# A change to a kernel

A Trainium2 kernel in raw Bass. Each change is traced through the code before it is run; then its result is given, and at the end why.

## The inputs

From the reference program:

~~~python
D_MODEL = 1024
BATCH = 1
SEQ = 1024
DEPTH = 1
DEC_BATCH = 8
DEC_SEQ = 1
PAST_LEN = 4096
PAGE_SIZE = 128
GLA_HEADS = 4
GLA_DK = 64
GLA_DV = 128
GLA_GATE_RANK = 16
GLA_GATE_TEMP = 16.0
GLA_CHUNK = 64
NSA_HEADS = 8
NSA_KV_HEADS = 2
NSA_GROUP = NSA_HEADS // NSA_KV_HEADS
NSA_HEAD_DIM = 64
CMP_LEN = 32
CMP_STRIDE = 16
CMP_HIDDEN = 128
SEL_BLOCK = 64
SEL_TOPK = 16
WINDOW = 512
NSA_QBLK = 64
D_FF = 4 * D_MODEL
EPS = 1e-6
NEG_SCORE = -1e9
FORCE_SCORE = 1e9
GLA_QK_W = GLA_HEADS * GLA_DK
GLA_V_W = GLA_HEADS * GLA_DV
NSA_Q_W = NSA_HEADS * NSA_HEAD_DIM
NSA_KV_W = NSA_KV_HEADS * NSA_HEAD_DIM
MIX_WIDTH = GLA_V_W + NSA_Q_W
IN_SIZES = (GLA_QK_W, GLA_QK_W, GLA_V_W, GLA_V_W, GLA_GATE_RANK, NSA_Q_W, 6 * NSA_KV_W, 3 * NSA_HEADS)
IN_WIDTH = 2 * GLA_QK_W + 2 * GLA_V_W + GLA_GATE_RANK + NSA_Q_W + 6 * NSA_KV_W + 3 * NSA_HEADS
kernel_name = 'hymba_gla_nsa_sandwich_decoder_step'
~~~

The reference program's inputs, by name, type and shape:

~~~text
x_prompt: float32 [1, 1024, 1024]
x_sample: float32 [8, 1, 1024]
cache_nsa_kv: float32 [1, 320, 128, 4, 2, 64]
state_nsa_win: float32 [1, 8, 512, 2, 2, 64]
state_gla: float32 [1, 8, 4, 64, 128]
page_table: int32 [8, 32]
norm_mix_pre: float32 [1, 1024]
norm_mix_post: float32 [1, 1024]
w_in: float32 [1, 1024, 2856]
w_gla_gate: float32 [1, 16, 256]
b_gla_gate: float32 [1, 256]
gla_norm: float32 [1, 128]
w_cmpk_1: float32 [1, 32, 64, 128]
pe_cmpk: float32 [1, 32, 64]
w_cmpk_2: float32 [1, 128, 64]
w_cmpv_1: float32 [1, 32, 64, 128]
pe_cmpv: float32 [1, 32, 64]
w_cmpv_2: float32 [1, 128, 64]
w_out: float32 [1, 1024, 1024]
norm_ffn_pre: float32 [1, 1024]
norm_ffn_post: float32 [1, 1024]
w_ff_up: float32 [1, 1024, 4096]
w_ff_down: float32 [1, 4096, 1024]
~~~

## The kernel

This version passes the check below. Parts that the changes do not touch are left out, as marked.

~~~python
from contextlib import ExitStack
import concourse.bass as bass
from concourse import mybir
FP32 = mybir.dt.float32
INT32 = mybir.dt.int32
ALU = mybir.AluOpType
ACT = mybir.ActivationFunctionType
AX = mybir.AxisListType
ds = bass.ds
D = 1024
T = 1024
B = 8
N = T + B
P = 128
KD = D // P
CH = N // 3
PAST = 4096
# ... lines 18 to 24 left out
CLEN, CSTR, CHID = 32, 16, 128
# ... lines 26 to 38 left out
NCS = (PAST + 1 - CLEN) // CSTR + 1
# ... lines 40 to 61 left out
    M.X = sb("X", [P, QT, D])
    M.hT = sb("hT", [P, KD, N])
    M.Zf = sb("Z", [P, 24 * N])
    M.Z = M.Zf[:, :].rearrange("p (a n) -> p a n", n=N)
    M.ring = sb("ring", [P, 4096])
    M.wt = M.ring[:, :].rearrange("p (s k c) -> p s k c", s=2, c=P)
    M.srow = sb("srow", [P, 4128])
    M.misc = sb("misc", [P, 2560])
    M.Xs = M.misc[0:B, 0:D]
    M.rows = M.srow[:, 0:2 * D].rearrange("p (a d) -> p a d", a=2)
    M.norm_steps = 0
    M.dense = None
    M.ident = sb("ident", [P, P])
    M.ones = sb("ones", [P, P])
    M.nw = sb("nw", [P, 2, KD])
    M.eps = sb("eps", [P, 1])
    M.one = sb("one", [P, 1])
    M.gn = sb("gn", [P, 1])
    M.bg = sb("bg", [P, 2])
    M.wg = sb("wg", [RANK, 256])
    M.gt = sb("gt", [P, QT, NGATE])
    M.sg = sb("sg", [B, 3, B])
    M.zs = sb("zs", [P, 22, B])
    M.pn = sb("pn", [1, 2 * H])
    M.pages = M.Z[:, Z_Q, 0:B * NPAGES].bitcast(INT32)
    M.idx = sb("idx", [P, B * 4], mybir.dt.uint32)
    M.pick = sb("pick", [P, 8], mybir.dt.uint32)
    M.PS = ctx.enter_context(nc.psum_tensor("PS", [P, 8, 512], FP32))
    M.wsm = M.Zf[:, 23 * N:23 * N + KD * (RANK + NGATE)].rearrange("p (k c) -> p k c", k=KD)
    M.mid_steps = 0
    M.sems = {}
# ... lines 93 to 96 left out
    M.sem = sem
    M.passing = []
    def sem_of_stage(name):
        M.sems[name] = nc.alloc_semaphore(name=name)
        M.passing.append(name)
        return M.sems[name]
    M.sem_of_stage = sem_of_stage
def end_of_stage(nc, M):
    nc.clear_and_free_semaphores([M.sems.pop(name) for name in M.passing])
    M.passing = []
# ... lines 107 to 146 left out
class Seven:
    def __init__(self, M, kinds, parts, sums, before=None):
# ... lines 149 to 152 left out
        self.last = self.opening = None
        self.s1, self.s2, self.s4 = (sums[:, i * 512:(i + 1) * 512].rearrange("p (k c) -> p k c", c=P) for i in range(3))
        self.base = dict(prod=0, act=0, dve=0, sums=0, load=[0, 0]) if before is None else before.end()
    def end(self):
        b, NP = self.base, len(self.kinds)
        return dict(prod=b["prod"] + 7 * NP, sums=b["sums"] + 4 * NP,
# ... lines 159 to 169 left out
    def wait_sums(self, eng, n, count):
        eng.wait_ge(self.sums_r, self.base["sums"] + 4 * n + count)
# ... lines 172 to 242 left out
        self.nc, self.M, self.use, self.front, self.back, self.early = nc, M, use, front, back, early
# ... lines 244 to 292 left out
        nc, M, n, t = self.nc, self.M, self.toks(i), self.order[i]
# ... lines 294 to 348 left out
def phase_norms(nc, M, A, O, block, norm, feed=None):
# ... lines 350 to 393 left out
    def _(pe):
        def turn_back(i):
# ... lines 396 to 407 left out
        for i in range(NT + PLAG):
            if front is not None and norm.early <= i < NT:
                norm.turn(pe, i)
            if back is not None and i >= PLAG:
                turn_back(i - PLAG)
# ... lines 413 to 415 left out
    def _(act):
        if use == 0:
            nc.scalar.activation(st[:, 1, NT - 1:NT], M.one[:, 0:1], ACT.Sqrt, scale=1.0)
        def diagonal(i):
# ... lines 420 to 423 left out
            nc.scalar.activation(diag[0:n, i % 2, 0:n], M.ident[0:n, 0:n], ACT.Copy, scale=st[0:n, 3, i:i + 1])\
# ... lines 425 to 486 left out
def sample_constants(M):
# ... lines 488 to 496 left out
    K.selr, K.cmpb, K.gsum = take(32), take(NCS), take(16, 16)
# ... lines 498 to 502 left out
    K.pm, K.c32, K.off, K.ptf = scratch[:, 177:178], scratch[:, 178:179], scratch[:, 179:180], scratch[:, 180:244]
    K.which = M.X[:, 7, 7972 - 7 * D:7980 - 7 * D]
    return K
def gate_seg(M, a, h, n=HN):
# ... lines 507 to 513 left out
def phase_project(nc, M, A, O):
# ... lines 515 to 527 left out
    M.pe = M.misc[:, 192:224].rearrange("p (v j) -> p v j", v=2)
    M.w2 = M.misc[:, 224:352].rearrange("p (v d) -> p v d", v=2)
    M.slope = M.misc[:, 608:616].rearrange("p (k g) -> p k g", k=KVH)
    M.qsc = M.misc[:, 616:620]
    M.nsl = M.misc[:, 620:628].rearrange("p (g k x) -> p g k x", g=G4, k=KVH)
    M.tri = M.misc[:, 628:756]
    M.eg = M.misc[:, 2400:2416].rearrange("p (b a) -> p b a", a=2)
    M.ends = M.misc[:, 2432:2464].rearrange("p (a c) -> p a c", a=2)
    M.state = Xf[:, 0:2048].rearrange("p (b a v) -> p b a v", b=B, a=2)
    M.w1 = M.ring[:, :].rearrange("p (v j f) -> p v j f", v=2, f=CHID)
# ... lines 538 to 569 left out
    with nc.Block() as block_:
        @block_.sync
        def _(sp):
            def store(t):
# ... lines 574 to 590 left out
            for n in range(2, NP):
                for t in in_slots(7 * (n - 2), 7 * (n - 1)):
                    store(t)
# ... lines 594 to 630 left out
        def _(pool):
# ... lines 632 to 641 left out
            def sample_numbers():
                for h in range(H):
                    pool.memset(M.slope[:, h // G4, h % G4:h % G4 + 1], 2.0 ** (-8.0 * (h + 1) / H)).then_inc(slr, 1)
                for r, pat, base, cm in ((K.post, [[1, 2], [0, 8], [4, 16]], 0, 0), (K.biasw, [[1, P]], 0, 0),
                                         (K.cmpb, [[CSTR, NCS]], CLEN - 1 - PAST, 0), (K.offrow, [[1, 4], [0, 8], [4, 4]], 0, 0),
# ... lines 647 to 723 left out
        def _(act):
            def kv_rows(t):
# ... lines 726 to 729 left out
                if s == 0:
# ... lines 731 to 733 left out
                    nc.scalar.activation(st[0:n, s, 0:512], M.PS[0:n, 4, :], ACT.Copy)
                    nc.scalar.activation(st[0:n, s, 512:768], M.PS[0:n, 5, 0:256], ACT.Copy).then_inc(rows[0], 1)
# ... lines 736 to 773 left out
            for n in range(NP):
                for e in range(7):
                    slot = 7 * n + e
                    if slot == 0:
                        act.wait_ge(small, 1)
                        for h in range(2):
                            nc.scalar.activation(M.Z[0:RANK + NGATE, Z_SM, h * HN:(h + 1) * HN]
                                                 .rearrange("p (c n) -> p c n", n=CW),
                                                 M.PS[64 * h:64 * h + RANK + NGATE, 4 + 2 * h:6 + 2 * h, 0:CW],
                                                 ACT.Copy).then_inc(smv, 1)
# ... lines 784 to 814 left out
                    if n < AT_Q:
                        nc.scalar.activation(out, bank_view(M, n, e), ACT.Copy).then_inc(st_.act, 1)
# ... lines 817 to 977 left out
def phase_mid(nc, M, A, O):
# ... lines 979 to 996 left out
    M.hb = M.misc[:, 604:606]
    M.kcT, M.vcp = M.misc[:, 0:NCP], M.misc[:, 64:64 + P]
# ... lines 999 to 1015 left out
    with nc.Block() as block:
# ... lines 1017 to 1076 left out
        def _(pe):
# ... lines 1078 to 1120 left out
            def outputs(t):
# ... lines 1122 to 1140 left out
            def turn_back(t):
# ... lines 1142 to 1174 left out
            for t in range(QT):
                if t >= 2:
                    turn_back(t - 2)
# ... lines 1178 to 1186 left out
                outputs(t)
            turn_back(QT - 2)
            pe.wait_ge(soe, 2)
            nc.tensor.matmul(M.PS[:, VT, 32:64], M.ones[:, :], sq32, start=True, stop=True).then_inc(so, 1)
            turn_back(QT - 1)
# ... lines 1192 to 1200 left out
        def _(act):
            def vk_new():
                act.wait_ge(vtd, 1)
                for a in range(2):
                    nc.scalar.activation(vr[a], M.PS[0:B, VT, 256 * a:256 * (a + 1)], ACT.Copy)
                nc.scalar.activation(kr, M.PS[0:B, KT, 0:256], ACT.Copy).then_inc(vke, 1)
            def vk(t):
# ... lines 1208 to 1210 left out
                nc.scalar.activation(vtk[:, t % 2], M.PS[:, VT, :].rearrange("p (a n) -> p a n", n=P), ACT.Copy)
                if t - 2 in CONV_AT:
                    v = CONV_AT.index(t - 2)
                    act.wait_ge(conv, v + 1)
                    nc.scalar.activation(hid[:, v, :, :].rearrange("p h n -> p (h n)"), M.PS[:, KT, 256:256 + 2 * NCP], ACT.Copy)
                    nc.scalar.activation(M.hb[:, v:v + 1], M.PS[:, KT, 256 + 2 * NCP:257 + 2 * NCP], ACT.Copy).then_inc(hbr, 1)
                nc.scalar.activation(kltk[:, t % 2], M.PS[:, KT, 0:256].rearrange("p (a n) -> p a n", n=P), ACT.Copy)\
                  .then_inc(vke, 1)
            def out(t):
# ... lines 1220 to 1222 left out
                nc.scalar.activation(Osb[:, t % 2].rearrange("p (q a) n -> p q (a n)", q=2), M.PS[:, OB:OB + 2, 0:256],
                                     ACT.Copy).then_inc(oev, 1)
# ... lines 1225 to 1235 left out
            for t in range(QT):
# ... lines 1237 to 1240 left out
                if t == QT - 1:
                    act.wait_ge(so, 1)
                    nc.scalar.activation(o32.rearrange("p (a q b) -> p q a b", a=2, q=2),
                                         M.PS[:, VT:VT + 2, 0:16].rearrange("p q (a b) -> p q a b", b=B), ACT.Copy)\
# ... lines 1245 to 1256 left out
            nc.scalar.activation(M.kcT, M.PS[:, OB, 0:NCP], ACT.Copy)
            nc.scalar.activation(M.vcp[0:NCP, :], M.PS[0:NCP, OB + 1, 0:P], ACT.Copy)
        @block.vector
        def _(dve):
# ... lines 1261 to 1294 left out
            def sums(t):
# ... lines 1296 to 1316 left out
            for t in range(QT):
# ... lines 1318 to 1326 left out
                sums(t)
# ... lines 1328 to 1370 left out
def phase_attend(nc, M, A, O, block):
    PW = T + RWIN + 64
    SEL0, WIN0, CMP0 = 0, T, T + RWIN
    CMP, SEL, WINB = 0, 1, 2
# ... lines 1375 to 1391 left out
    def chunks(n):
        qt, gp, j0, ls, lw = shape(n)
        out = [[(SEL, c // 512, c, min(512, ls - c))] for c in range(0, ls, 512)]
# ... lines 1395 to 1403 left out
    def pieces(n):
        qt, gp, j0, ls, lw = shape(n)
        return (SEL, SEL0, ls), (WINB, WIN0, lw), (CMP, CMP0, NCP)
    def tiles(n):
        qt, gp, j0, ls, lw = shape(n)
        return ([(SEL, SEL0 + c, P, c // P) for c in range(0, ls, P)]
# ... lines 1410 to 1417 left out
    M.all_groups, M.all_units, M.all_chunks = first_group[NSU], NSU, first_chunk[NSU]
# ... lines 1419 to 1471 left out
    def _(act):
        def exps(n, g, k):
# ... lines 1474 to 1483 left out
        def move(n, j):
# ... lines 1485 to 1488 left out
            nc.scalar.activation(ptile[gc % 4][0:w, :], M.PS[0:w, 4 + gc % 2, :], ACT.Copy).then_inc(moved[0], 1)
        def y_out(n):
            qt, gp = SU[n]
            act.wait_ge(pvg, first_group[n + 1])
            nc.scalar.activation(M.hT[:, 4 + 2 * gp:6 + 2 * gp, qt * P:(qt + 1) * P],
                                 M.PS[:, 6 + n % 2, 0:2 * P].rearrange("p (g n) -> p g n", g=2), ACT.Copy)\
              .then_inc(yev, 1)
        def weigh(n, g):
            m = 2 * n + g
            act.wait_ge(rcr, m + 1)
            for kvh, br, c, w in weighted(n, on_scalar=True):
                last = nc.scalar.activation(p_of(n, g, kvh)[:, c:c + w], p_of(n, g, kvh)[:, c:c + w], ACT.Copy,
                                            scale=rc[:, m % NSLOT, br, kvh:kvh + 1])
            last.then_inc(norma, 1)
        for n in range(-2, NSU):
            J = stages(n)
            for i in range(J):
# ... lines 1506 to 1512 left out
                for k in share(12, i, J):
                    if k < 6 and 0 <= n + 1 < NSU:
                        exps(n + 1, 1, k)
                    if k >= 6 and n + 2 < NSU:
                        exps(n + 2, 0, k - 6)
# ... lines 1518 to 1579 left out
    def _(pe):
# ... lines 1581 to 1611 left out
        def values(n, j):
# ... lines 1613 to 1623 left out
        for n in range(-2, NSU):
            J = stages(n)
            for i in range(J):
                for j in pair(n, i):
                    turn(n, j)
                for j in pair(n, i - 1):
                    values(n, j)
# ... lines 1631 to 1633 left out
            for j in pair(n, J - 1):
                values(n, j)
def phase_sample(nc, M, A, O, block_, norm):
    K, S = M.K, M.sem
    NG, NS, NPAIR, R, NT4 = 8, 4, B // 2, 16, 8
    EVENS, NODD = 128, NCS // 2
# ... lines 1640 to 1649 left out
    hid = M.srow[:, 512:512 + 4 * NCS].rearrange("p (v h n) -> p v h n", v=2, h=2)
# ... lines 1651 to 1653 left out
    kcT, kwT = Zf[:, 11008:11008 + NCS], Zf[:, 11264:11776]
    tab2 = M.srow[0:R, 3584:3844].rearrange("p (a j) -> p a j", a=NPAIR)
    tab1, pint, pflt = Zf[0:R, 10240:10305], Zf[0:R, 10308:10436].bitcast(INT32), Zf[0:R, 10436:10564]
    marks, places, pages_of = Zf[0:R, 10564:10629], Zf[0:R, 10632:10648], Zf[0:R, 10648:10664]
    tags, spread = Zf[0:R, 10664:10680], Zf[0:R, 10680:10744].rearrange("p (c s) -> p c s", c=4)
# ... lines 1659 to 1661 left out
    pcT = M.misc[:, 64:96].rearrange("p (n x) -> p n x", n=2)
    Sw = [M.misc[:, 352:481], M.misc[:, 606:735]]
    pc = M.misc[0:R, K.spare:K.spare + 256]
    imp = M.misc[0:R, K.spare + 256:K.spare + 256 + NSELS]
# ... lines 1666 to 1668 left out
    cmax, cneg, csum, crec, top, Mx = st[0:R, 28:29], st[0:R, 29:30], st[0:R, 30:31], st[0:R, 31:32], st[0:R, 32:40], st[0:2, 40:72]
    win = A["state_nsa_win"][0].rearrange("b (c p) w h d -> b w p c (h d)", p=P)
    def tail(p, at, n, rows=P):
        base = 20224 if p < NPAIR - 1 else 0
# ... lines 1673 to 1704 left out
    kwt, kwe, ws, wsv = S("kw_turned"), S("kw_moved"), S("win_scores"), S("win_scores_moved")
    epe, eact, edve = S("choice_on_tensor"), S("choice_on_scalar"), S("choice_on_vector")
# ... lines 1707 to 1712 left out
    CEX, PCV = range(1, 3)
    SNV, CMX, IMR, LST, PCG, IDX, SEL = range(1, 8)
# ... lines 1715 to 1718 left out
        return 6 * b + what
    def on_cmb(b, v, what):
        return 6 * b + 3 * v + what
    def choice_pe(p, what):
        return 5 * p + what
    def choice_act(p, what):
        return 2 * p + what
    def choice_dve(p, what):
        return 7 * p + what
    def on_pe(p, what):
        return 12 * p + what
    def on_act(p, what):
        return 8 * p + what
    def on_dve(p, what):
# ... lines 1733 to 1739 stand in the diff
    def sequences(tau, off):
        b = tau - off
        return b // 16 if b >= 0 and b % 16 == 0 and b // 16 < B else None
    def pairs(tau, off):
        b = sequences(tau, off)
        return b // 2 if b is not None and b % 2 == 1 else None
    def group(tau):
        b, i = divmod(tau, 16)
        return (b, i // 2) if i % 2 == 1 and b < B else None
    def mix_slot(s):
        n, i = divmod(s, 7)
        return n, st_mix.order(n)[i]
    def mix_bank(n, e):
        return 4 if e in (M5, M3) else bank_of(M, n, e)
# ... lines 1754 to 1760 left out
    def late_bank(p):
        return 5 if p < NPAIR - 1 else 7
# ... lines 1763 to 1765 left out
    def _(pool):
# ... lines 1767 to 1773 left out
        def pick(p, q):
            if q == 0:
                pool.wait_ge(edve, choice_dve(p, IDX))
# ... lines 1777 to 1788 left out
        pool.iota(tab2[:, :, 0:64].rearrange("p a (m e) -> p a m e", e=2), pattern=[[0, NPAIR], [2048, 32], [1025, 2]],
# ... lines 1790 to 1803 left out
        for tau in range(LAST):
            for q in range(4):
                if pairs(tau, PICK0 + 2 * q) is not None:
                    pick(pairs(tau, PICK0 + 2 * q), q)
# ... lines 1808 to 1811 left out
            for n in range(KD // 2):
                if tau == (136 if n == 0 else MIX0 + 12 + 14 * (n - 1)):
# ... lines 1814 to 1816 left out
    def _(sp):
        def window_rows(p):
            if p >= 1:
                sp.wait_ge(tpe, on_pe(p - 1, PV))
            if p == NPAIR - 1:
# ... lines 1822 to 1838 left out
            if kh == 0:
                gla = A["w_out"][0, 0:GH * DV].rearrange("(k p) c -> p k c", p=P)
                sp.dma_start(out_piece(i), gla[:, :, c]).then_inc(wol, 16)
                return
            nsa = A["w_out"][0, GH * DV:].rearrange("(q g d) c -> q d g c", q=KVH, d=HD)
            for q in range(KVH):
                sp.dma_start(out_piece(i)[q * HD:(q + 1) * HD], nsa[q, :, :, c]).then_inc(wol, 16)
        sp.wait_ge(S("pv_group"), M.all_groups)
        table = A["page_table"].rearrange("(a c) m -> c a m", c=2)
        window_keys(0)
        for b2 in range(2):
            sp.dma_start(pint[8 * b2:8 * b2 + 8, :].rearrange("p (a m) -> p a m", a=NPAIR),
                         table[b2:b2 + 1].to_broadcast([8, NPAIR, NPAGES])).then_inc(pgl, 16)
        for tau in range(LAST):
            if sequences(tau, 14) is not None and sequences(tau, 14) + 1 < B:
# ... lines 1854 to 1860 stand in the diff
                sp.wait_ge(xt, NG * B)
                mix_weights(sp, M, A, 0)
                sp.dma_start(M.hT[:, 4:8, 0:T], kept_rows(O)[:, 4:8, :]).then_inc(back, 16)
                mix_weights(sp, M, A, 1)
            if tau == 140:
                sp.wait_ge(conv, on_conv(B, 0))
                for i in range(2):
                    out_weights(i)
            for n in range(2, KD // 2):
# ... lines 1870 to 1876 stand in the diff
                mix_loads(sp, M, A)
    @block_.tensor
    def _(pe):
        def conv_piece(b, i):
            for m in range(3 * i, 3 * i + 3):
                what, j = ((VV, 0), (VV, 1), (UV, 0), (WV, 0), (UV, 1), (WV, 1))[m // 8], m % 8
                kind, v = what
                if j == 0:
                    if what == (VV, 0):
                        pe.wait_ge(xt, NG * b + 4)
                    if what == (UV, 0):
                        pe.wait_ge(xt, NG * b + 8)
                        pe.wait_ge(first, 2 * b + 1)
                    if what == (WV, 0):
# ... lines 1891 to 1899 left out
                r, e = j // 2, j % 2
                w = {VV: w1s[:, v, 1, j, :], UV: w1s[:, v, 0, j, :], WV: wab[v][:, j, :]}[kind]
                x = {VV: x2[0][:, r, v, :, e, :], UV: x2[1][:, r, v, :, e, :], WV: both_c[:, r, v, :, e, :]}[kind]
                last = nc.tensor.matmul(product(kind, v), w, x, start=(j == 0), stop=(j == 7))
                if j == 7:
                    last.then_inc(conv, 1)
        def window_keys(b):
            pe.wait_ge(wkl, 16 * (b + 1))
            if b >= 1:
                pe.wait_ge(kwe, b)
            for c in range(4):
                last = nc.tensor.transpose(M.PS[:, 2, c * P:(c + 1) * P], wK[:, c, :], M.ident[:, :])
            last.then_inc(kwt, 1)
        def window_scores(b):
# ... lines 1914 to 1921 stand in the diff
            last.then_inc(ws, 1)
        def compressed_keys(b):
            pe.wait_ge(gel, 4 * b + 2)
            if b >= 1:
                pe.wait_ge(vcv, b)
            for h in range(2):
                last = nc.tensor.matmul(M.PS[h * HD:(h + 1) * HD, 3, 0:NCS], M.w2[:, 0, :], hid[:, 0, h, :],
                                        start=True, stop=True)
            last.then_inc(kc, 1)
        def compressed_scores(b):
            pe.wait_ge(kcv, b + 1)
# ... lines 1933 to 1939 stand in the diff
            pe.wait_ge(kcv, b + 1)
            for n in range(2):
                w = min(P, NCS - n * P)
                for h in range(2):
                    last = nc.tensor.matmul(M.PS[0:w, 3, n * P + h * HD:n * P + (h + 1) * HD],
                                            hid[:, 1, h, n * P:n * P + w], M.w2[:, 1, :], start=True, stop=True)
            last.then_inc(vcd, 1)
        def new_scores(p):
            pe.wait_ge(csv, 2 * p + 1)
            for b2 in range(2):
                b = 2 * p + b2
                last = nc.tensor.matmul(M.PS[0:32, 7, 464:465], K.Qz[:, b, :], M.zs[:, Z_KV + 4:Z_KV + 5, b],
                                        start=(b2 == 0), stop=(b2 == 1))
            last.then_inc(epe, 1)
        def group_sum(p):
            pe.wait_ge(edve, choice_dve(p, IMR))
            nc.tensor.matmul(M.PS[0:R, 7, 256:320], K.gsum, imp[:, 0:64], start=True, stop=True).then_inc(epe, 1)
        def spread_places(p):
            pe.wait_ge(edve, choice_dve(p, LST))
            for c in range(4):
                last = nc.tensor.matmul(M.PS[32 * c:32 * c + 32, 7, 320:328], M.ident[0:R, 0:32],
                                        places[:, 8 * (c // 2):8 * (c // 2) + 8],
                                        start=True, stop=True)
            last.then_inc(epe, 1)
# ... lines 1964 to 1975 stand in the diff
            b2, half = divmod(q, 2)
            pe.wait_ge(joined, 4 * p + q + 1)
            if q == 0 and p >= 1:
                pe.wait_ge(tact, on_act(p - 1, OV))
            if q >= 1:
                pe.wait_ge(tact, on_act(p, q))
            for t in range(4):
                c = 4096 * b2 + 256 * (4 * half + t)
                last = nc.tensor.transpose(M.PS[:, 6, t * P:(t + 1) * P], Xf[:, c:c + P], M.ident[:, :])
            last.then_inc(tpe, 1)
        def block_products(p, b2):
            pe.wait_ge(tact, on_act(p, KM1 if b2 == 0 else KM3))
            if p >= 1:
                pe.wait_ge(tact, on_act(p - 1, YV))
            if p == NPAIR - 1:
                pe.wait_ge(eact, choice_act(p, PCV))
# ... lines 1992 to 1996 left out
        def turn_maxima(p):
            pe.wait_ge(tdve, on_dve(p, SSM))
            nc.tensor.transpose(M.PS[0:2, 6, 0:P], mm, M.ident[:, :]).then_inc(tpe, 1)
        def turn_back(p):
            pe.wait_ge(tdve, on_dve(p, NRP))
            nc.tensor.matmul(M.PS[:, late_bank(p), 498:500], maxima_row(p), M.ident[0:2, 0:2], start=True, stop=True).then_inc(tpe, 1)
        def sums(p):
            pe.wait_ge(tact, on_act(p, EX))
            nc.tensor.matmul(M.PS[:, late_bank(p), 496:498], K.cmat, lsum, start=True, stop=True).then_inc(tpe, 1)
        def turn_probs(p):
# ... lines 2007 to 2010 left out
        def values(p):
# ... lines 2012 to 2029 left out
        def outputs(p):
# ... lines 2031 to 2033 left out
            pe.wait_ge(eact, choice_act(p, PCV))
            Osb = branch_outputs(p).rearrange("p (b w x) -> p b w x", b=2, w=2)
            for b2 in range(2):
                b = 2 * p + b2
                y = M.PS[:, late_bank(p), 468 + H * b2:468 + H * (b2 + 1)]
                for n in range(2):
                    w = min(P, NCS - n * P)
                    nc.tensor.matmul(y, vc[0:w, b % 4, n, :], pcT[0:w, n, H * b2:H * (b2 + 1)], start=(n == 0), stop=False)
                for w in range(2):
                    last = nc.tensor.matmul(y, Osb[:, b2, w, :], SW[:, w, H * b2:H * (b2 + 1)], start=False, stop=(w == 1))
            last.then_inc(tpe, 1)
        def mix_piece(s, part):
            n, e = mix_slot(s)
            w = pair_slot(M, n)
            a, x = {M1: (block(w, 0, 0), X.h11), M2: (block(w, 0, 1), X.h21), M6: (st_mix.s2, X.t2),
                    M5: (st_mix.s1, X.t1), M7: (block(w, 1, 0), X.t3), M3: (st_mix.s4, X.h22),
                    M4: (block(w, 1, 1), X.t4)}[e]
            if part == 0:
                st_mix.wait_loaded(pe, n)
                if n == 0 and e == M1:
                    pe.wait_ge(cmb, on_cmb(B - 1, 1, 3))
                    pe.wait_ge(first, 2 * B)
                if n == 0 and e == M2:
                    pe.wait_ge(back, 16)
                    pe.wait_ge(kwe, B)
# ... lines 2059 to 2065 stand in the diff
                if e == M1 and n >= 1:
                    st_mix.wait_moved(pe, n - 1, M2)
                if e == M2 and n >= 1:
                    st_mix.wait_moved(pe, n - 1, M4)
                if e == M6:
                    st_mix.wait_moved(pe, n, M1)
                    st_mix.wait_sums(pe, n, 2)
                if e == M5:
                    if n >= 1:
                        st_mix.wait_moved(pe, n - 1, M3)
                    st_mix.wait_sums(pe, n, 1)
                if e == M7:
                    st_mix.wait_moved(pe, n, M6)
                    st_mix.wait_sums(pe, n, 3)
                if e == M3:
# ... lines 2081 to 2090 left out
        def new_rows_out():
            pe.wait_ge(tact, on_act(NPAIR - 1, YV))
            pe.wait_ge(wol, 16 * 6)
            for k in range(KD):
                new = M.hT[:, k, N - 32:N] if k < 4 else ynew[:, k - 4, :]
                for h in range(2):
                    last = nc.tensor.matmul(M.PS[32 * (k % 4):32 * (k % 4) + 32, 6 + h, :], new,
                                            out_piece(2 * (k // 4) + h)[:, k % 4, :], start=k < 4, stop=k >= 4,
                                            skip_group_check=True)
            last.then_inc(newp, 1)
        pe.wait_ge(S("y_moved"), M.all_units)
        for tau in range(LAST):
            b, i = divmod(tau - CONV, 16)
            if 0 <= b < B:
                conv_piece(b, i)
            for off, what in ((13, window_keys), (15, window_scores), (23, compressed_keys), (24, compressed_scores),
# ... lines 2107 to 2122 stand in the diff
            if tau == NEW_AT:
                new_rows_out()
            if tau == TURN_AT:
                norm.turn(pe, 0)
                pe.wait_ge(newm, 1)
                norm.turn(pe, 1)
            if 0 <= s < NMIX:
                mix_piece(s, part)
    @block_.scalar
    def _(act):
        def move_first(b, v):
            act.wait_ge(conv, on_conv(b, VV[v]))
            if b >= 1:
                act.wait_ge((kc, vcd)[v], b)
            w = product(VV, v)
            nc.scalar.activation(hid_half(v, 1), w[:, :, 1:EVENS], ACT.Copy)
            nc.scalar.activation(hid_half(v, 0), w, ACT.Copy).then_inc(first, 1)
# ... lines 2140 to 2143 left out
        def move_window_keys(b):
# ... lines 2145 to 2147 left out
            nc.scalar.activation(kwT, M.PS[:, 2, :], ACT.Copy).then_inc(kwe, 1)
        def move_compressed_keys(b):
            act.wait_ge(kc, b + 1)
            if b >= 1:
                act.wait_ge(cs, b)
            nc.scalar.activation(kcT, M.PS[:, 3, 0:NCS], ACT.Copy).then_inc(kcv, 1)
        def move_compressed_values(b):
            act.wait_ge(vcd, b + 1)
            if b >= 4:
                act.wait_ge(tpe, on_pe((b - 4) // 2, YT))
            for n in range(2):
                w = min(P, NCS - n * P)
                last = nc.scalar.activation(vc[0:w, b % 4, n, :], M.PS[0:w, 3, n * P:(n + 1) * P], ACT.Copy)
            last.then_inc(vcv, 1)
        def exp_compressed(p):
            act.wait_ge(edve, choice_dve(p, CMX))
            nc.scalar.activation(pc[:, 0:NCS], pc[:, 0:NCS], ACT.Exp, bias=cneg, accum_out=csum).then_inc(eact, 1)
        def move_compressed_probs(p):
# ... lines 2166 to 2174 stand in the diff
            if half == 0:
                act.wait_ge(newrow[b2], 32 * (p + 1))
            nc.scalar.activation(second_head_keys(b2, half, 0), second_head_keys(b2, half, 1), ACT.Copy).then_inc(joined, 1)
        def move_keys(p, q):
            act.wait_ge(tpe, on_pe(p, (KT0, KT1, KT2, KT3)[q]))
            if q >= 2:
                act.wait_ge(tpe, on_pe(p, SC0))
            elif p >= 1:
                act.wait_ge(tpe, on_pe(p - 1, SC1))
            nc.scalar.activation(keys_of(p)[:, 512 * (q % 2):512 * (q % 2 + 1)], M.PS[:, 6, :], ACT.Copy).then_inc(tact, 1)
        def exps(p):
            act.wait_ge(tdve, on_dve(p, NGR))
            nc.scalar.activation(block_scores(p), block_scores(p), ACT.Exp, bias=neg[:, 0:1], accum_out=lsum[:, 0:1])
            nc.scalar.activation(Sw[p % 2], Sw[p % 2], ACT.Exp, bias=neg[:, 1:2], accum_out=lsum[:, 1:2]).then_inc(tact, 1)
        def move_probs(p):
            act.wait_ge(tpe, on_pe(p, PTT))
            nc.scalar.activation(new_probs(p), M.PS[0:1, 6, 3 * P:3 * P + 32], ACT.Copy)
            nc.scalar.activation(turned_probs(p).rearrange("p k x -> p (k x)"), M.PS[:, 6, 0:3 * P], ACT.Copy)\
              .then_inc(tact, 1)
        def move_values(p):
            act.wait_ge(tpe, on_pe(p, PV))
            nc.scalar.activation(branch_outputs(p), M.PS[:, 6, :], ACT.Copy).then_inc(tact, 1)
        def store(p):
            act.wait_ge(tpe, on_pe(p, YT))
            if p == 0:
                act.wait_ge(zeroed, 1)
            for k in range(KVH):
                r = slice(k * HD, (k + 1) * HD)
                last = nc.scalar.activation(ynew[r, :, 24 + 2 * p:26 + 2 * p].rearrange("p g b -> p b g"),
                                            M.PS[r, late_bank(p), 468:468 + 2 * H].rearrange("p (b h) -> p b h", b=2)
                                            [:, :, k * G:(k + 1) * G], ACT.Copy)
            last.then_inc(tact, 1)
        for tau in range(LAST):
            for off, v, par in ((19, 0, 1), (22, 0, 0), (25, 1, 1), (27, 1, 0)):
                if sequences(tau, off) is not None:
                    gelu(sequences(tau, off), v, par)
            for off, v in ((14, 0), (17, 1)):
                if sequences(tau, off) is not None:
                    move_first(sequences(tau, off), v)
# ... lines 2214 to 2229 stand in the diff
                act.wait_ge(newp, 1)
                nc.scalar.activation(M.rows[:, 1, :].rearrange("p (h n) -> p h n", h=2), M.PS[:, 6:8, :], ACT.Copy)\
                  .then_inc(newm, 1)
            if tau == TURN_AT:
                for i in range(norm.early):
                    norm.square(act, i)
            s, part = divmod(tau - MIX0 - 2, 2)
            if 0 <= s < NMIX and part == 0:
                n, e = mix_slot(s)
                if e in st_mix.on_act(n):
                    st_mix.wait_product(act, n, e)
                    nc.scalar.activation(mix_halves(n, e), mix_view(n, e), ACT.Copy).then_inc(st_mix.act, 1)
    @block_.vector
    def _(dve):
# ... lines 2244 to 2264 left out
        def page_tables():
# ... lines 2266 to 2272 left out
            f = pflt.rearrange("p (a m e) -> p a m e", a=NPAIR, e=1).to_broadcast([R, NPAIR, NPAGES, 2])
# ... lines 2274 to 2284 left out
        def move_window_scores(b):
# ... lines 2286 to 2289 left out
            if b % 2 == 1:
                dve.wait_ge(wsv, b)
            nc.vector.tensor_tensor(Sw[p % 2][:, 0:P], M.PS[:, 4, 0:P], K.biasw if b % 2 == 0 else Sw[p % 2][:, 0:P],
                                    ALU.add).then_inc(wsv, 1)
        def move_compressed_scores(b):
# ... lines 2295 to 2300 left out
            nc.vector.tensor_tensor(pc[:, 0:NCS], M.PS[0:R, 7, 0:NCS], K.cmpb[0:R, :] if b % 2 == 0 else pc[:, 0:NCS],
                                    ALU.add).then_inc(csv, 1)
        def move_new_scores(p):
# ... lines 2304 to 2307 left out
            nc.vector.tensor_copy(Sw[p % 2][0:32, P:P + 1], M.PS[0:32, 7, 464:465]).then_inc(edve, 1)
        def max_compressed(p):
            dve.wait_ge(csv, 2 * p + 2)
            ch(nc.vector.reduce_max(cmax, pc[:, 0:NCS], AX.X))
            nc.vector.tensor_scalar_mul(cneg, cmax, -1.0).then_inc(edve, 1)
        def importance(p):
            dve.wait_ge(eact, choice_act(p, CEX))
            ch(nc.vector.reciprocal(crec, csum))
            ch(nc.vector.tensor_scalar(pc[:, 0:NCS], pc[:, 0:NCS], crec, None, ALU.mult))
            ch(nc.vector.reduce_sum(imp[:, 0:64], pc.rearrange("h (s n) -> h s n", n=4), AX.X))
            nc.vector.tensor_tensor(imp[:, 1:64], imp[:, 1:64], pc[:, 3:252:4], ALU.add).then_inc(edve, 1)
        def select(p):
            dve.wait_ge(epe, choice_pe(p, GS))
            ch(nc.vector.tensor_copy(imp[:, 0:64], M.PS[0:R, 7, 256:320]))
# ... lines 2322 to 2334 left out
            nc.vector.tensor_tensor(spread, tags.rearrange("p (c s) -> p c s", c=1).to_broadcast([R, 4, R]),
                                    M.ident[0:R, 0:13:4].rearrange("p (c s) -> p c s", s=1).to_broadcast([R, 4, R]),
                                    ALU.mult).then_inc(edve, 1)
            nc.vector.tensor_scalar(pc[:, 0:NCS], pc[:, 0:NCS], K.gcm[:, p:p + 1], None, ALU.mult).then_inc(edve, 1)
        def indices(p):
# ... lines 2340 to 2346 left out
            nc.vector.tensor_scalar(M.pick[:, 0:8], first16, 16.0, lane16, ALU.mult, ALU.add).then_inc(edve, 1)
        def place_bias(p):
            if p >= 1:
                dve.wait_ge(tpe, on_pe(p - 1, PTT))
            if p == NPAIR - 1:
# ... lines 2352 to 2357 left out
            last.then_inc(edve, 1)
        def score_maxima(p):
            dve.wait_ge(tpe, on_pe(p, SC1))
            dve.wait_ge(edve, choice_dve(p, SEL))
            dve.wait_ge(wsv, 2 * p + 2)
# ... lines 2363 to 2365 left out
        def maxima(p):
# ... lines 2367 to 2371 left out
        def negate(p):
            dve.wait_ge(tpe, on_pe(p, BK))
            nc.vector.tensor_copy(neg, M.PS[:, late_bank(p), 498:500]).then_inc(tdve, 1)
        def weights(p):
# ... lines 2376 to 2396 left out
        nc.vector.memset(pc[:, NCS:256], 0.0)
        for tau in range(LAST):
            if tau == 16:
                sum_taps()
            if tau == 18:
                page_tables()
            if group(tau) is not None and tau >= 8:
                turn_blocks(*group(tau))
            for off, c in ((12, 0), (13, 1), (14, 2), (16, 3)):
                if sequences(tau, off) is not None:
                    sum_blocks(sequences(tau, off), c)
            for off, what, v in ((19, odd_outputs, 0), (22, even_outputs, 0), (25, odd_outputs, 1), (27, even_outputs, 1)):
                if sequences(tau, off) is not None:
                    what(sequences(tau, off), v)
# ... lines 2411 to 2421 stand in the diff
                if tau == at:
                    mix_sum(i)
            s, part = divmod(tau - MIX0 - 2, 2)
            if 0 <= s < NMIX and part == 0:
                n, e = mix_slot(s)
                if e in st_mix.on_dve(n):
                    st_mix.wait_product(dve, n, e)
                    st_mix.wait_moved(dve, n, {M2: M1, M7: M5, M3: M6}[e])
                    nc.vector.tensor_tensor(mix_halves(n, e), mix_view(n, e), mix_halves(n, e), ALU.add)\
                      .then_inc(st_mix.dve, 1)
def mix_views(M):
    X = M.mix = Mem()
    X.st = M.dense = Seven(M, ["first"] * (KD // 2), [3] * (KD // 2), M.srow[:, 2048:3584], M.dense)
    X.st.last, X.st.opening = KD // 2 - 1, 0
# ... lines 2436 to 2454 left out
class Nested:
# ... lines 2456 to 2469 left out
    def __init__(self, M):
        self.M = M
# ... lines 2472 to 2474 left out
        self.last, self.relu = M.sem("nested_last"), M.sem("nested_relu")
# ... lines 2476 to 2491 left out
        sums = [M.misc[:, 512 * i:512 * (i + 1)] for i in (2, 3, 4, 0, 1)] + [Xf[:, a:a + 512] for a in (2048, 2560, 3072)]
        self.last_sums = [M.Zf[:, 14592 + 512 * i:15104 + 512 * i].rearrange("p (k c) -> p k c", k=2) for i in range(3)]
        self.wsum = [x.rearrange("p (k c) -> p k c", k=2) for x in sums]
        self.dsum = [M.srow[:, 1032 + 2 * HB * i:1032 + 2 * HB * (i + 1)].rearrange("p (k n) -> p k n", k=2) for i in range(6)]
        self.B = [M.Zf[:, 8256 + KQ * HN * i:8256 + KQ * HN * (i + 1)].rearrange("p (k n) -> p k n", n=HN) for i in range(2)]
# ... lines 2497 to 2517 left out
    def weights(self, n):
# ... lines 2519 to 2527 left out
    def bank(self, n, e):
        turn = 2 * (n // 2 % 2)
        return (turn if e in (M1, M6, M7, M4) else 2 - turn) + 4 * (1 - n % 2)
    def view(self, n, e):
        return self.M.PS[:, self.bank(n, e):self.bank(n, e) + 2, 0:HB]
# ... lines 2533 to 2581 left out
class Feed:
# ... lines 2583 to 2585 left out
        self.nc, self.M, self.N_, self.norm, self.hwr = nc, M, M.nested, norm, M.sem("hT_written")
# ... lines 2587 to 2623 left out
    def transform_weights(self, pool, g, what, p, second=False):
# ... lines 2625 to 2632 left out
    def weight_sum(self, pool, g, j, i):
        N_, n = self.N_, RNG * g + j
        x, at = N_.weights(n), 3 * n + i
# ... lines 2636 to 2649 left out
    def product(self, pe, n, e):
        N_, nc, M = self.N_, self.nc, self.M
        g, j = divmod(n, RNG)
        a, b = N_.weights(n), N_.data(n)
# ... lines 2654 to 2690 left out
        for k in range(2):
            for c in range(2):
                last = nc.tensor.matmul(M.PS[:, N_.bank(n, e) + c, 0:HB], x[:, k, c * P:(c + 1) * P], y[:, k, :],
                                        start=e in (M1, M2, M5) and k == 0, stop=k == 1, skip_group_check=True)
        last.then_inc(N_.prod, 1)
    def copy(self, act, n, e):
        N_ = self.N_
        N_.wait_product(act, n, e)
        self.nc.scalar.activation(N_.part(N_.u(1, 0), e), N_.view(n, e), ACT.Copy).then_inc(N_.act, 1)
# ... lines 2700 to 2848 left out
def phase_ffn(nc, M, A, O, block_, feed):
# ... lines 2850 to 2894 left out
    def _(pool):
        transform, whole, sums = feed.transform_weights, feed.whole, feed.weight_sums
        for g in range(ROUNDS):
            n = RNG * g
            if g >= 1:
                transform(pool, g, "IT A11", 0)
                sums(pool, g, 0)
# ... lines 2902 to 2909 left out
            sums(pool, g, 1)
# ... lines 2911 to 2914 left out
            sums(pool, g, 2)
            sums(pool, g, 3)
# ... lines 2917 to 2921 left out
            sums(pool, g, 4)
            sums(pool, g, 5)
            sums(pool, g, 6)
# ... lines 2925 to 2929 left out
            sums(pool, g, 7)
# ... lines 2931 to 2937 left out
            sums(pool, g, 8)
            sums(pool, g, 9)
            sums(pool, g, 10)
            N_.wait_chain(pool, n + 7)
            whole(pool, 5, 6, 0, ALU.subtract)
            sums(pool, g, 11)
            sums(pool, g, 12)
            sums(pool, g, 13)
# ... lines 2946 to 2957 left out
    def _(act):
        for g in range(ROUNDS):
# ... lines 2960 to 2968 left out
            if g == 0:
                act.wait_ge(hwr, 2 * (QT + 1))
                nothing = M.one[:, 0:1].rearrange("p (k x) -> p k x", x=1).to_broadcast([P, KQ, HN])
                for m, t in ((0, 0), (1, 1), (0, 1), (1, 0)):
                    nc.scalar.activation(N_.y(m, t), nothing, ACT.Copy, scale=0.0).then_inc(N_.zero, 1)
# ... lines 2974 to 3020 left out
    M = Mem()
# ... lines 3022 to 3024 left out
        M.packed = nc.dram_tensor("packed_rows", [pool_rows // 8, 8 * 2 * KVH * HD], FP32).ap()
        M.packed_blocks = nc.dram_tensor("packed_blocks", [pool_rows // 4, 4 * 2 * KVH * HD], FP32).ap()
# ... lines 3027 to 3032 left out
        M.nested = Nested(M)
# ... lines 3034 to 3061 left out
~~~

## The check

Each version is built for the chip and then run in the instruction-level simulator with its race detector on. The run must end, and the outputs must be finite and agree with the reference within bounds. A version can fail by a data race, a semaphore race, a deadlock, NaN or inf, wrong values, a read of memory that it has not written, or a refusal by the build. The simulator fills memory that was never written with NaN and refuses most reads of bytes that still belong to an earlier tile.

## Change 1, to the kernel above

~~~diff
--- before.py
+++ after.py
@@ -1733,7 +1733,7 @@
         return 4 * p + what
     def product(kind, v):
         return M.PS[:, v if kind is VV else int(kind is WV), 0:256].rearrange("p (h n) -> p h n", h=2)
-    CONV, MIX0, PICK0 = 11, 11 + 16 * B, 31
+    CONV, MIX0, PICK0 = 11, 11 + 16 * B, 37
     NMIX = 7 * (KD // 2)
     NEW_AT, TURN_AT = MIX0 + 2 * (NMIX - 2), MIX0 + 2 * (NMIX - 1)
     LAST = MIX0 + 2 * NMIX + 2
@@ -1854,7 +1854,7 @@
                 window_keys(sequences(tau, 14) + 1)
             if pairs(tau, 27) is not None:
                 window_rows(pairs(tau, 27))
-            for b2, off in ((0, 34), (1, 38)):
+            for b2, off in ((0, 40), (1, 44)):
                 if pairs(tau, off) is not None:
                     new_rows(pairs(tau, off), b2)
             if tau == 128:
@@ -1870,7 +1870,7 @@
                 if tau == MIX0 + 14 * (n - 1):
                     st_mix.wait_product(sp, n - 2, M4)
                     mix_weights(sp, M, A, n)
-            if tau == 16 * (B - 1) + 57:
+            if tau == 16 * (B - 1) + 63:
                 sp.wait_ge(tact, on_act(NPAIR - 1, YV))
                 for i in range(2, 4):
                     out_weights(i)
@@ -1914,8 +1914,6 @@
             pe.wait_ge(kwe, b + 1)
             if b >= 1:
                 pe.wait_ge(wsv, b)
-            if b >= 2 and b % 2 == 0:
-                pe.wait_ge(eact, choice_act(b // 2 - 1, PCV))
             for c in range(4):
                 last = nc.tensor.matmul(M.PS[32 * c:32 * c + 32, 4, 0:P], K.Qz[:, b, :], kwT[:, c * P:(c + 1) * P],
                                         start=True, stop=True)
@@ -1933,7 +1931,7 @@
             if b % 2 == 1:
                 pe.wait_ge(edve, choice_dve(b // 2, SNV))
             elif b >= 2:
-                pe.wait_ge(edve, choice_dve(b // 2 - 1, SEL))
+                pe.wait_ge(eact, choice_act(b // 2 - 1, PCV))
             nc.tensor.matmul(M.PS[0:32, 7, 0:NCS], K.Qz[:, b, :], kcT, start=True, stop=True).then_inc(cs, 1)
         def compressed_values(b):
             pe.wait_ge(gel, 4 * b + 4)
@@ -1964,12 +1962,10 @@
             nc.tensor.matmul(M.PS[:, 7, 328:392], M.ones[0:R, :], spread.rearrange("p c s -> p (c s)"),
                              start=True, stop=True).then_inc(epe, 1)
         def turn_compressed(p):
-            pe.wait_ge(edve, choice_dve(p, PCG if p < NPAIR - 1 else SEL))
-            pe.wait_ge(wsv, 2 * p + 2)
+            pe.wait_ge(edve, choice_dve(p, SEL))
             for n in range(2):
                 w = min(P, NCS - n * P)
-                bank = 4 if p < NPAIR - 1 else 7
-                last = nc.tensor.transpose(M.PS[0:w, bank, P + n * R:P + (n + 1) * R], pc[:, n * P:n * P + w],
+                last = nc.tensor.transpose(M.PS[0:w, 7, P + n * R:P + (n + 1) * R], pc[:, n * P:n * P + w],
                                            M.ident[0:R, 0:R])
             last.then_inc(epe, 1)
         def turn_blocks_keys(p, q):
@@ -2059,7 +2055,6 @@
                     pe.wait_ge(vcv, B)
                 if n == 0 and e == M5:
                     pe.wait_ge(wsv, B)
-                    pe.wait_ge(eact, choice_act(NPAIR - 2, PCV))
                     pe.wait_ge(tact, on_act(NPAIR - 2, YV))
                 if n == 0 and e in (M5, M6, M7, M4):
                     pe.wait_ge(X.hsum, {M5: 1, M6: 2, M7: 3, M4: 4}[e])
@@ -2107,16 +2102,16 @@
                               (28, compressed_values)):
                 if sequences(tau, off) is not None:
                     what(sequences(tau, off))
-            for off, what in ((10, new_scores), (27, group_sum), (30, spread_places), (30, turn_compressed)):
+            for off, what in ((10, new_scores), (27, group_sum), (36, spread_places), (38, turn_compressed)):
                 if pairs(tau, off) is not None:
                     what(pairs(tau, off))
-            for q, off in ((0, 40), (1, 41), (2, 44), (3, 45)):
+            for q, off in ((0, 46), (1, 47), (2, 50), (3, 51)):
                 if pairs(tau, off) is not None:
                     turn_blocks_keys(pairs(tau, off), q)
-            for b2, off in ((0, 43), (1, 47)):
+            for b2, off in ((0, 49), (1, 53)):
                 if pairs(tau, off) is not None:
                     block_products(pairs(tau, off), b2)
-            for off, what in ((48, turn_maxima), (49, turn_back), (51, sums), (51, turn_probs), (53, values), (55, outputs)):
+            for off, what in ((54, turn_maxima), (55, turn_back), (57, sums), (57, turn_probs), (59, values), (61, outputs)):
                 if pairs(tau, off) is not None:
                     what(pairs(tau, off))
             s, part = divmod(tau - MIX0, 2)
@@ -2166,9 +2161,8 @@
             act.wait_ge(epe, choice_pe(p, PCT))
             if p >= 1:
                 act.wait_ge(tpe, on_pe(p - 1, YT))
-            bank = 4 if p < NPAIR - 1 else 7
-            nc.scalar.activation(pcT[:, 0, :], M.PS[:, bank, P:P + R], ACT.Copy)
-            nc.scalar.activation(pcT[0:NCS - P, 1, :], M.PS[0:NCS - P, bank, P + R:P + 2 * R], ACT.Copy).then_inc(eact, 1)
+            nc.scalar.activation(pcT[:, 0, :], M.PS[:, 7, P:P + R], ACT.Copy)
+            nc.scalar.activation(pcT[0:NCS - P, 1, :], M.PS[0:NCS - P, 7, P + R:P + 2 * R], ACT.Copy).then_inc(eact, 1)
         def join_keys(p, q):
             b2, half = divmod(q, 2)
             act.wait_ge(picked[q], 32 * (p + 1))
@@ -2214,16 +2208,16 @@
             for off, what in ((13, move_window_keys), (23, move_compressed_keys), (28, move_compressed_values)):
                 if sequences(tau, off) is not None:
                     what(sequences(tau, off))
-            for off, what in ((24, exp_compressed), (30, move_compressed_probs)):
+            for off, what in ((24, exp_compressed), (38, move_compressed_probs)):
                 if pairs(tau, off) is not None:
                     what(pairs(tau, off))
-            for q, off in ((0, 38), (1, 39), (2, 42), (3, 43)):
+            for q, off in ((0, 44), (1, 45), (2, 48), (3, 49)):
                 if pairs(tau, off) is not None:
                     join_keys(pairs(tau, off), q)
-            for q, off in ((0, 40), (1, 41), (2, 44), (3, 45)):
+            for q, off in ((0, 46), (1, 47), (2, 50), (3, 51)):
                 if pairs(tau, off) is not None:
                     move_keys(pairs(tau, off), q)
-            for off, what in ((49, exps), (51, move_probs), (53, move_values), (55, store)):
+            for off, what in ((55, exps), (57, move_probs), (59, move_values), (61, store)):
                 if pairs(tau, off) is not None:
                     what(pairs(tau, off))
             if tau == NEW_AT + 1:
@@ -2411,11 +2405,11 @@
             for off, what in ((15, move_window_scores), (24, move_compressed_scores)):
                 if sequences(tau, off) is not None:
                     what(sequences(tau, off))
-            for off, what in ((10, move_new_scores), (24, max_compressed), (25, importance), (28, select), (30, indices),
-                              (30, place_bias)):
+            for off, what in ((10, move_new_scores), (24, max_compressed), (25, importance), (34, select), (36, indices),
+                              (36, place_bias)):
                 if pairs(tau, off) is not None:
                     what(pairs(tau, off))
-            for off, what in ((47, score_maxima), (48, maxima), (49, negate), (51, weights)):
+            for off, what in ((53, score_maxima), (54, maxima), (55, negate), (57, weights)):
                 if pairs(tau, off) is not None:
                     what(pairs(tau, off))
             for i, at in enumerate((129, 140, 142, 144)):
~~~

### Trace

1. Hunks in order.
 - `PICK0` 31→37: Pool picks move six steps later.
 - SP `new_rows` 34/38→40/44; late `out_weights` step `16*(B-1)+57`→`+63`.
 - `window_scores` loses its `eact` PCV wait (bank 4).
 - `compressed_scores`, even b: waits `eact` PCV of the earlier pair instead of `edve` SEL (bank 7).
 - `turn_compressed`: waits SEL for every pair, loses the `wsv` wait, and writes bank 7 columns 128:160 always instead of bank 4.
 - Mix M5 loses its PCV wait.
 - PE: spread 30→36, turn_compressed 30→38, late stages +6.
 - ACT: `move_compressed_probs` reads bank 7, 30→38; late stages +6.
 - DVE: select 28→34, indices and place_bias 30→36, late stages +6.

2. Columns of bank 7. NCS = 4065//16+1 = 255. Scores take 0:255 (partitions 0:32), group sum 256:320, spread 320:328 and 328:392, new scores 464. The transposes give 128:144 and 144:160, overlapping the score columns. Are those scores already consumed? `max_compressed` waits `csv, 2 * p + 2`, and later edve values follow it on DVE. `turn_compressed` waits `choice_dve(p, SEL)` = 7p+7, the last of the pair, so both score moves are done. This closes.

3. Bank collisions around the transposes. The DVE readers of bank 7 are move_new_scores, select, indices and place_bias, all at or before SEL. The Trainium skill on PSUM says two engines on one bank and quadrant collide, so the ACT read needs a guard against the next PE write. That write is `compressed_scores(2p+2)` at step 16(2p+2)+24, pair offset 40. It now waits `choice_act(p, PCV)` = 2p+2, signalled by the second of the two ACT copies at 38. ACT itself waits PCT = 5p+5 before reading. No writer stands between. For odd b, SNV of its own pair is waited, and its pair's even score already passed the PCV wait. Closed on both sides.

4. Reuse of `pc`. The next `move_compressed_scores` writes `pc` from scores that PE issued only after PCV(p), hence after the transposes of `pc` completed. PCG = 7p+5 scales `pc` before SEL. Ordered.

5. Semaphore counts under the new schedule.
 - epe per pair: new_scores 10, group_sum 27, spread 36 (two increments), turn 38, five in all; the next pair's new_scores is at 42.
 - eact: exp 24, move 38, next exp 56.
 - edve: 10, 24, 25, 34 (two), 36 (two), next at 42.
 Each stays in the order of its constants, so `5 * p`, `2 * p` and `7 * p` hold.

6. Bank 4 waits removed. `window_scores` still waits `wsv, b` for the DVE read of bank 4. The only other user of bank 4 in this loop was the compressed transpose, now gone. M5 still waits `wsv, B`. Nothing remains for PCV to protect there.

7. Deadlock across pairs, middle trip p=1 (base step 48). `move_compressed_probs(1)` at 86 waits YT(0), PE outputs(0) at 16+61 = 77. `place_bias(1)` at 84 waits PTT(0), at 73. `move_compressed_values(4)` at 92 waits YT(0), at 77. `window_rows(1)` on SP at 75 waits PV(0), `values(0)` at 75; values needs only loads issued earlier. New rows for pair 0 are issued at 56 and 60, before SP blocks. The pick at 85 waits IDX, at 84. No cycle shows.

8. Is a DVE or ACT early item held by a late PE item of the same step? Of the early waits on late results, those of step 7 have several steps of margin each except SP's, and SP's is not on PE's path to `values`. Double-buffered `Sw[p % 2]`: window scores of pair p+2 start at that pair's offset −1, and the older pair's probability turning falls at offset 57−64 = −7. The order of work survives; the guard lines at 2286 to 2289 are left out.

9. Last trip, p=3 (base 112). turn_compressed at 150, block products at 161 and 165, outputs and store at 173, late `out_weights` at 175, `NEW_AT` = 139+52 = 191, LAST = 197. `block_products(3, ...)` waits PCV(3), so bank 7 is free for the late work. SP's `mix_weights(3)` at 167 still precedes 175. `new_rows(3, 1)` at 156 follows the SP wait at 153 on M4 of n=0 (PE step 151 or 152), which needs nothing from it. Everything fits before NEW_AT.

10. Pair 2 against the mix. Its outputs move from 135 to 141, past MIX0 = 139. M5 of n=0 waits `on_act(NPAIR - 2, YV)`, stored by ACT at 141. If M5 stood at s=0 (step 139), PE would wait on its own later outputs and hang. What is printed: M2 waits `vcv, B`, produced at step 140, so M2 cannot be s=0; M1's waits (`cmb`, `first`) need nothing from PE after 138. At s=1 or later, outputs(2) at step 141 precede the mix piece in the loop body. `order(n)` is left out, with `opening` = 0 marking the first round as special, so this stays an open risk rather than a finding.

11. Does pair 2's late data overlap mix data? `tail` gives pairs 0 to 2 a base of 20224 and the last pair 0, which suggests the mix takes the former region. `mix_sum` runs on DVE at 140, 142 and 144, now around outputs(2). Its waits and the views of `mix_views` are left out, so no race is shown. `store(2)` at 141 on ACT precedes the first ACT mix move at 141, which stands later in the same step.

12. Operands. The transpose into `M.PS[0:w, 7, ...]` and the ACT copies from bank 7 have the same shapes as the last pair's before the change. No accumulation group is open in bank 7 at that moment: new_scores ends with its second matmul, and group_sum and spread are start and stop. Clearing bits harms nothing.

13. Weighing. The riskiest new access is the transpose into score columns of bank 7. It is closed by `choice_dve(p, SEL)` before and by `choice_act(b // 2 - 1, PCV)` after. The residual risk is the first mix round meeting pair 2's delayed end, whether as a hang or as an unguarded overlap, and the printed lines show neither. The forecast is that the version passes.

Verdict before the run: it passes the check (chance of passing: 71 in 100).

### Result

The version deadlocked.

~~~text
DeadlockException: Deadlock detected!
simulate(): machine quiescent with 5 timeline(s) still parked — deadlock:
  Core 0: PE waits for ACT, ACT waits for PE.
  Core 0: PE is stuck at I-7355 (EventSemaphore, just before kernel.py:2082): tail_on_scalar (Sem199) is 23 and must be >= 24. ACT I-8126 (Activation, kernel.py:2197) would add 1, but comes 4 instructions after I-8121, where ACT is stuck; 8 more instructions would add to it.
  Core 0: ACT is stuck at I-8121 (EventSemaphore, just before kernel.py:2155): vc_done (Sem236) is 7 and must be >= 8. PE I-7365 (Matmult, kernel.py:1942) would add 1, but comes 9 instructions after I-7355, where PE is stuck.
  Core 0: DVE is stuck at I-8998 (EventSemaphore, just before kernel.py:2424): product_done (Sem129) is 77 and must be >= 80. PE I-7369 (Matmult, kernel.py:2082) would add 1, but comes 13 instructions after I-7355, where PE is stuck; 27 more instructions would add to it.
  Core 0: SP is stuck at I-6378 (DMACopy, kernel.py:1831): blocks_gathered0 (Sem221) is 96 and must be >= 128. PL I-6262 (DMACopy, kernel.py:1783) would add 16, but comes 2 instructions after I-6259, where PL is stuck; 1 more instruction would add to it.
  Core 0: PL is stuck at I-6259 (EventSemaphore, just before kernel.py:1783): choice_on_vector (Sem247) is 24 and must be >= 27. DVE I-9033 (TensorTensor, kernel.py:2329) would add 1, but comes 19 instructions after I-8998, where DVE is stuck; 3 more instructions would add to it.
~~~

## Trying a fix

Step 10 found it: `tail_on_scalar` at 23 of 24 is M5's YV wait at 139; ACT waits `vc_done` 8, PE's step 140, before `store(2)` at 141. Starting the mix six steps later, with its later `mix_sum` calls, restores the order and keeps the wait guarding bank 5.

~~~diff
--- before.py
+++ after.py
@@ -1734,5 +1734,5 @@
     def product(kind, v):
         return M.PS[:, v if kind is VV else int(kind is WV), 0:256].rearrange("p (h n) -> p h n", h=2)
-    CONV, MIX0, PICK0 = 11, 11 + 16 * B, 37
+    CONV, MIX0, PICK0 = 11, 17 + 16 * B, 37
     NMIX = 7 * (KD // 2)
     NEW_AT, TURN_AT = MIX0 + 2 * (NMIX - 2), MIX0 + 2 * (NMIX - 1)
@@ -2413,5 +2413,5 @@
                 if pairs(tau, off) is not None:
                     what(pairs(tau, off))
-            for i, at in enumerate((129, 140, 142, 144)):
+            for i, at in enumerate((129, 146, 148, 150)):
                 if tau == at:
                     mix_sum(i)
~~~

`outputs(2)` and `store(2)` at 141 now precede M5 at 145, and `compressed_values(7)` at 140 no longer stands behind it. The mix, its derived steps and the later `mix_sum` calls regain their distance to the delayed tail, with `select(3)` again just before the second sum. The risk is a left-out fixed step, or mix data overlapping pair 3's later use of `pc` or bank 7. Both seem less likely than a pass. Chance of passing: 83 in 100.

The patched version passed the check.

The run confirms that the later mix start ends the deadlock; the patched version was not run on a chip. It cures the fault: the YV wait stays and can now be met. That M5 also writes bank 5 rests on left-out lines of `mix_piece`. By loop order `MIX0` = 141 would suffice for this wait, and no run tested the `mix_sum` hunk alone.

## Why change 1 failed

The rule comes from the code and the message: an in-order stream cannot pass a wait whose increment depends on its own later instruction. Before the change, offset 55 put `outputs(2)` and `store(2)` at 135, ahead of the mix. The same unsatisfiable wait would hang a chip, since the Trainium skill on hangs lists unsatisfiable semaphore waits as a cause (not run).

The trace in hindsight. Step 10 reached this self-wait, though the message shows it closing sooner, through `compressed_values(7)` at step 140: "If M5 stood at s=0 (step 139), PE would wait on its own later outputs and hang." It then only excluded M2 and left M5's slot as an open risk.

Printed lines pointed to M5 being first. `{M5: 1, M6: 2, M7: 3, M4: 4}` pairs M5 with the first `hsum` count, and `enumerate((129, 140, 142, 144))` schedules the first sum at 129, ten steps before the failing version's MIX0, while the other three fall at 140 and after. M6 and M7 also wait on earlier products. This does not print the order, but it makes slot 0 the likely place. The message settles it: PE stops at M5's wait before it reaches `compressed_values(7)`.

Step 11 cited only 140, 142 and 144 and dropped 129, the telling number. Step 9's "Everything fits before NEW_AT" tested pair 3 against the end, while the tight bound was pair 2 against MIX0. Step 13 then weighed bank 7 above the open cycle. The patched version leaves the bank 7 guards as the change set them, and it passes. Step 6 called the compressed transpose the only other user of bank 4 in the loop, though `mix_bank` puts M5 and M3 there too; the fault does not turn on this. Nor does it turn on step 3's list of the DVE readers of bank 7, which omits `move_compressed_scores` and, after SEL, `negate(3)`, whose `late_bank(3)` is 7.

To carry over. When software-pipeline offsets are raised, recompute the absolute step of every stage that a fixed-step phase waits on, here `store(2)` at 80 + offset against MIX0 = 139, and move one or the other. A wait whose count can be reached only after a later instruction of the same in-order stream is a certain hang, also where the dependence runs through another engine, as here through ACT.
